# A change to a kernel

A Trainium2 kernel in Tile. Each change is traced through the code before it is run; then its result is given, and at the end why.

## The inputs

From the reference program:

~~~python
D_MODEL = 1024
BATCH = 1
SEQ = 128
DEPTH = 2
DEC_BATCH = 1
DEC_SEQ = 256
PAST_LEN = 128
GRID_W = 64
HA = 4
DK_A = 64
DV_A = 64
WA = HA * DK_A
HB = 4
DQK_B = 32
DV_B = 64
WB = HB * 2 * DQK_B
HC = 4
DK_C = 64
DV_C = 64
WC = HC * DK_C
HD = 4
DK_D = 64
DV_D = 64
WD = HD * DK_D
N_BRANCH = 4
BRANCH_W = 256
FFN_DIM = 2816
SHORT_CONV = 3
CHUNK = 64
Q_BLOCK = 128
ROPE_BASE = 10000.0
EPS = 1e-6
N_MOD = 9
IN_SIZES = (WA, WA, WA, WA, 2 * HA, 2 * HA,
            WB, WB, HB * DV_B,
            WC, WC, WC, WC, 2 * HC, 2 * HC,
            WD, WD, WD, WD,
            N_BRANCH * D_MODEL)
N_IN = sum(IN_SIZES)
kernel_name = 'hybrid_diffusion_trunk_step'
~~~

## The kernel

This version passes the check below. Parts that the changes do not touch are left out, as marked.

~~~python
import math
from contextlib import ExitStack, contextmanager
import concourse.bass as bass
import concourse.tile as tile
from concourse import mybir
F32 = mybir.dt.float32
F32R = mybir.dt.float32r
I32 = mybir.dt.int32
AF = mybir.ActivationFunctionType
ALU = mybir.AluOpType
AX = mybir.AxisListType.X
PSUM = bass.MemoryType.PSUM
DRAM = bass.MemoryType.DRAM
D = 1024
T = 384
TP = 128
KD = 8
FF = 2816
KF = 22
EPS = 1e-6
RANGES = ((0, 128), (128, 384))
C_AQ, C_AK, C_AV, C_AZ = 0, 256, 512, 768
# ... lines 23 to 27 left out
C_MERGE = 3872
K_ID, K_UF, K_UB, K_LF, K_LB, K_REL, K_PF, K_PB, K_SEL = [128 * i for i in range(9)]
# ... lines 30 to 35 stand in the diff
    i = np.arange(128)
    c = np.zeros((128, NCONST), np.float32)
    c[:, K_ID:K_ID + 128] = np.eye(128)
# ... lines 39 to 53 left out
    ar = ((t // 64).astype(f32)[:, None] * freqs).astype(f32)
    ac = ((t % 64).astype(f32)[:, None] * freqs).astype(f32)
    cos32 = np.concatenate([np.cos(ar), np.cos(ar), np.cos(ac), np.cos(ac)], 1)
    sin32 = np.concatenate([-np.sin(ar), np.sin(ar), -np.sin(ac), np.sin(ac)], 1)
    rope = np.stack([np.tile(cos32, (1, 8)), np.tile(sin32, (1, 8))], 1).astype(f32)
    rope = np.ascontiguousarray(rope.reshape(2, 128, 2, 256).transpose(1, 0, 2, 3))
# ... lines 60 to 65 stand in the diff
        self.I, self.O = ins, outs
        self.cst_ap, self.rope_ap = cst, rope
        self.es = ExitStack()
    def pool(self, name, bufs=1, space=None, **kw):
        if space is None:
            return self.tc.tile_pool(name=name, bufs=bufs, reuse_waits="tile", **kw)
        return self.tc.tile_pool(name=name, bufs=bufs, space=space, **kw)
    def open_base(self):
        e = self.es.enter_context
        self.const = e(self.pool("const"))
        self.wp = e(self.pool("wp"))
# ... lines 77 to 82 stand in the diff
    def mmps(self, n=T, name="mm"):
        return self.pm.tile([128, n], F32, tag="mm", name=name)
    def mxps(self, shape, name="mx"):
        return self.px.tile(shape, F32, tag="mx", name=name)
    def newton(self, out, src, scale, eps, n):
# ... lines 88 to 92 left out
        for _ in range(3):
# ... lines 94 to 96 left out
    def split_unit(self, src, shape):
        nc = self.nc
        hi = self.wp.tile(shape, F32R, tag="whi", name="whi", bufs=3)
        lo = self.wp.tile(shape, F32R, tag="wlo", name="wlo", bufs=3)
        nc.scalar.copy(hi, src)
        nc.vector.tensor_tensor(lo, src, hi.bitcast(F32), op=ALU.subtract)
        return hi, lo
    def load_raw(self, ap, shape):
        raw = self.wp.tile(shape, F32, tag="raw", name="raw", bufs=3)
        self.nc.sync.dma_start(raw, ap)
        return raw
    def wcols(self, w, c0, n=256):
        return self.load_raw(w[:, c0:c0 + n].rearrange("(k p) n -> p k n", p=128), [128, KD, n])
    def mm3(self, ps, w, x, start, stop):
        nc = self.nc
        nc.tensor.matmul(ps, w[0], x[0], start=start, stop=False)
        nc.tensor.matmul(ps, w[0], x[1], start=False, stop=False)
        nc.tensor.matmul(ps, w[1], x[0], start=False, stop=stop)
    def block(self, ps, w, x, nk=KD):
        for k in range(nk):
            self.mm3(ps, (w[0][:, k], w[1][:, k]), (x[0][:, k], x[1][:, k]), k == 0, k == nk - 1)
    def setup(self):
        nc, I = self.nc, self.I
        self.cst = self.const.tile([128, NCONST], F32, name="cst")
        nc.sync.dma_start(self.cst, self.cst_ap)
        self.xT = self.wp.tile([128, KD, T], F32, tag="xy", name="xT", bufs=1)
# ... lines 123 to 129 stand in the diff
            cp = self.mxps([128, 16])
            nc.tensor.transpose(cp, crow, self.k(K_ID)[0:16, 0:16])
            nc.scalar.activation(out=self.cond, in_=cp, func=AF.Silu)
            for l in range(2):
                rows = ip.tile([128, 128], F32, name=f"rows{l}")
                nc.scalar.dma_start(rows[R_G:R_G + 24], I["norm_g"][l].rearrange("n (k p) -> (n k) p", p=128))
                nc.scalar.dma_start(rows[R_B:R_B + 72], I["b_ada"][l].rearrange("(m p) -> m p", p=128))
                nc.scalar.dma_start(rows[R_CV:R_CV + 18], I["dn_conv_w"][l].rearrange("t (k p) -> (t k) p", p=128))
                for i, nm in enumerate(("dn_norm_g", "da_norm_g", "ml_norm_g", "ret_norm_g")):
                    nc.scalar.dma_start(
                        rows[R_NG + i:R_NG + i + 1].rearrange("o (r d) -> o r d", r=2),
                        I[nm][l:l + 1].unsqueeze(1).to_broadcast([1, 2, 64]),
# ... lines 142 to 152 left out
            for b in range(3):
                xr = ip.tile([128, D], F32, tag="xr", name="xr", bufs=2)
                nc.sync.dma_start(xr, I["x_prompt"][0] if b == 0 else I["x_sample"][0, 128 * (b - 1):128 * b])
                for hf in range(2):
                    tp = self.mxps([128, 4, 128])
                    for kk in range(4):
                        c0 = (hf * 4 + kk) * 128
                        nc.tensor.transpose(tp[:, kk], xr[:, c0:c0 + 128], self.k(K_ID))
                    nc.vector.tensor_copy(self.xT[:, 4 * hf:4 * hf + 4, 128 * b:128 * b + 128], tp)
    def ada_rows(self, l, mod, p):
        nc = self.nc
        cond = self.cond.rearrange("p (s k) -> p k s", s=2)
        row = p.tile([2, D], F32, tag="mrow", name="mrow", bufs=2)
        for hf in range(2):
            ps = self.pm.tile([2, 512], F32, tag="mm", name="arow")
            for j in range(2):
                raw = self.wcols(self.I["w_ada"][l], mod * D + 512 * hf + 256 * j)
                for kk in range(KD):
                    nc.tensor.matmul(ps[:, 256 * j:256 * j + 256], cond[:, kk], raw[:, kk],
                                     start=(kk == 0 and j == 0), stop=(kk == KD - 1 and j == 1))
            nc.scalar.copy(row[:, 512 * hf:512 * hf + 512], ps)
        tp = self.mxps([128, 8, 2])
        for kk in range(KD):
            nc.tensor.transpose(tp[:, kk], row[:, 128 * kk:128 * kk + 128], self.k(K_ID)[0:2, 0:2])
        b = self.prm[l][:, R_B + 8 * mod:R_B + 8 * mod + 8]
        nc.vector.tensor_tensor(self.mods[l][:, :, 8 * mod:8 * mod + 8].rearrange("p s k -> p k s"), tp,
                                b.unsqueeze(2).to_broadcast([128, 8, 2]), op=ALU.add)
    def ada(self, l, mod):
        nc = self.nc
        xa = self.wp.tile([128, 2, 32], F32, tag="xa", name="xa", bufs=2)
        for j in range(4):
            raw = self.wcols(self.I["w_ada"][l], mod * D + 256 * j)
            acc = [self.wp.tile([128, 256], F32, tag="acc", name="acc", bufs=4) for _ in range(2)]
# ... lines 186 to 190 left out
                t = self.wp.tile([128, 256], F32, tag="acc", name="acct", bufs=4)
# ... lines 192 to 194 left out
                tr = self.wp.tile([128, 256], F32, tag="acc", name="accr", bufs=4)
# ... lines 196 to 200 left out
        ps = self.mxps([128, 2, 8])
# ... lines 202 to 213 left out
    def sq_begin(self):
        self.sqacc = self.wp.tile([128, T], F32, tag="sqacc", name="sqacc", bufs=1)
        self.sqn = 0
# ... lines 217 to 234 left out
        ps = self.mxps([128, 3])
# ... lines 236 to 247 left out
            t = self.wp.tile([128, T], F32, tag="nt", name="nt", bufs=2)
# ... lines 249 to 257 left out
    def gates(self, l, n, f):
        g = self.small.tile([128, 2, 8], F32, tag="gt", name="gt")
        self.nc.vector.tensor_scalar_mul(g, self.mods[l][:, :, (3 * n + 2) * 8:(3 * n + 3) * 8], f)
        return g
    def resid(self, g, d, ps):
        nc = self.nc
        for s, (a, e) in enumerate(RANGES):
            nc.vector.scalar_tensor_tensor(
                self.xT[:, d, a:e], ps[:, a:e], g[:, s, d:d + 1], self.xT[:, d, a:e], op0=ALU.mult, op1=ALU.add
            )
        self.sq_add(d)
    def ffn(self, l, i, jobs):
        nc, I = self.nc, self.I
        g = None
# ... lines 272 to 320 stand in the diff
            w = self.split_unit(raw[:, :, 128 * m:128 * m + 128], [128, KD, 128])
            ps = self.mmps()
            self.block(ps, w, self.h)
            evac(m, ps)
    def proj_tm(self, l, c0, evac):
        raw = self.wcols(self.I["w_in"][l], c0)
        w = [self.split_unit(raw[:, 4 * m:4 * m + 4], [128, 4, 256]) for m in range(2)]
        for b in range(3):
            ps = self.mmps(256)
            for k in range(KD):
# ... lines 331 to 334 left out
                self.nc.tensor.matmul(ps, xl, hi, start=False, stop=(k == KD - 1))
            evac(b, ps)
    def proj_gates(self, l, raw=None):
        nc = self.nc
        raw = self.wp.tile([128, KD, 128], F32, tag="raw", name="raw", bufs=3)
        nc.vector.memset(raw, 0.0)
        wi = self.I["w_in"][l].rearrange("(k p) n -> p k n", p=128)
        for i, c0 in enumerate((C_BETA, C_ALPHA, C_CI, C_CF)):
            nc.sync.dma_start(raw[:, :, 32 * i:32 * i + 8], wi[:, :, c0:c0 + 8])
        w = self.split_unit(raw, [128, KD, 128])
        ps = self.mmps()
        self.block(ps, w, self.h)
# ... lines 347 to 356 stand in the diff
        nc.vector.tensor_tensor(ov, ov, r.unsqueeze(2).to_broadcast([128, 12, 64]), op=ALU.mult)
        gc = self.prm[l][:, R_NG + m:R_NG + m + 1] if gcol is None else gcol
        out = self.bp.tile([128, 2, T], F32, tag="br", name="br", bufs=4)
        for f in range(2):
            tp = self.mxps([128, T])
            for b in range(3):
                nc.tensor.transpose(tp[:, 128 * b:128 * b + 128], o[:, b, 128 * f:128 * f + 128], self.k(K_ID))
            if gate is None:
                nc.vector.tensor_scalar_mul(out[:, f], tp, gc)
            else:
                nc.vector.scalar_tensor_tensor(out[:, f], tp, gc, gate[:, f], op0=ALU.mult, op1=ALU.mult)
# ... lines 368 to 374 stand in the diff
    def log1p_exp_neg(self, out, e, shape):
        nc = self.nc
        z = self.small.tile(shape, F32, tag="lz%d" % len(shape), name="lz")
        q = self.small.tile(shape, F32, tag="lq%d" % len(shape), name="lq")
# ... lines 379 to 397 left out
    def gate_stage(self, l, keep, p):
        nc, I = self.nc, self.I
# ... lines 400 to 406 left out
        tp = self.mxps([128, 3, 128])
        for b in range(3):
            nc.tensor.transpose(tp[:, b], grow[:, 128 * b:128 * b + 128], self.k(K_ID))
        gt = p.tile([128, 3, 4, 8], F32, tag="gtok", name="gtok")
# ... lines 411 to 455 left out
        be = p.tile([36, 3], F32, tag="be", name="be")
# ... lines 457 to 467 left out
        mr = p.tile([36, T], F32, tag="mr", name="mr")
# ... lines 469 to 528 left out
    def mix_ret(self, l, p):
        nc, I = self.nc, self.I
# ... lines 531 to 562 left out
        self.proj_fm(l, C_DK, lambda m, ps: nc.scalar.mul(kT[:, m], ps, 0.125))
        self.proj_tm(l, C_DV, lambda b, ps: nc.scalar.copy(v[:, b], ps))
        self.proj_fm(l, C_DG, lambda m, ps: self.silu_gate(p, gate[:, m], ps))
        qx = p.tile([128, 2, 2, 2, 128], F32, name="rqx")
        for d in range(2):
            for a in range(2):
                nc.gpsimd.tensor_tensor(qx[:, d, a], qT[:, a, 128:T].rearrange("p (b t) -> p b t", b=2),
                                        qd[:, d, a].unsqueeze(1).to_broadcast([128, 2, 128]), op=ALU.mult)
        kx = {}
        def kscaled(b, ds):
            tp = self.mxps([128, 256])
# ... lines 574 to 580 stand in the diff
        def outer(b, d):
            ps = self.mxps([128, 2, 2, 64])
            for a in range(2):
                nc.tensor.matmul(fl(ps[:, a]), kx[b, d][:, 128 * a:128 * a + 128], v[:, b, 128 * a:128 * a + 128],
                                 start=(a == 0), stop=(a == 1))
# ... lines 586 to 592 stand in the diff
                    hs = slice(64 * r, 64 * r + 64)
                    ts = slice(128 * b, 128 * b + 128)
                    nc.tensor.matmul(ps[:, a], kT[hs, a, ts], qT[hs, a, ts], start=(a == 0), stop=(a == 1))
                nc.vector.tensor_tensor(at[:, r::2], ps, dm[:, 0, r::2], op=ALU.mult)
            ps = self.mxps([128, 256])
            first = True
            if state:
                for d in range(2):
                    for a in range(2):
                        nc.tensor.matmul(ps[:, 128 * a:128 * a + 128], qx[:, d, a, b - 1], fl(state[d][:, d, a]),
# ... lines 603 to 619 left out
        attend(2, (S1, S))
        attend(0, None)
# ... lines 622 to 628 stand in the diff
                nc.sync.dma_start(self.O["new_ret"][0, l, d].rearrange("(a r) k v -> r k a v", r=2)[r], t[hs])
        return self.finish(p, l, 3, o, gate)
    def mix_mlstm(self, l, p):
        nc, I = self.nc, self.I
        mb = p.tile([128, 2, 4, T], F32, name="mb")
        for d in range(2):
            nc.sync.dma_start(mb[:, d], self.scrM[d].unsqueeze(0).to_broadcast([128, 4, T]))
        sip = self.pair_rows(p, self.scrS, "sip")
        S = self.load_states(p, I["state_mlstm_C"][0, l], 65, "cs0", I["state_mlstm_n"][0, l])
# ... lines 638 to 657 left out
        for b in (1, 2, 0):
            for d in range(2):
                ts = slice(128 * b, 128 * b + 128)
                for h in range(4):
                    nc.vector.tensor_scalar(mb[:, d, h, ts], mb[:, d, h, ts], self.av[:, d, b, h:h + 1], 0.0,
                                            op0=ALU.subtract, op1=ALU.max)
                nc.scalar.activation(out=mb[:, d, :, ts], in_=mb[:, d, :, ts], func=AF.Exp, scale=-1.0)
                nc.gpsimd.tensor_tensor(mb[:, d, :, ts], mb[:, d, :, ts],
                                        self.k((K_UF, K_UB)[d]).unsqueeze(1).to_broadcast([128, 4, 128]), op=ALU.mult)
        kx = {}
        def kscaled(b, ds):
            tp = self.mxps([128, 256])
# ... lines 670 to 676 stand in the diff
        def outer(b, d):
            ps = self.mxps([128, 2, 2, 65])
            for a in range(2):
                nc.tensor.matmul(fl(ps[:, a]), kx[b, d][:, 128 * a:128 * a + 128], fl(v[:, b, 2 * a:2 * a + 2]),
# ... lines 681 to 696 left out
        def attend(b, state):
# ... lines 698 to 705 left out
            for d in range(2):
# ... lines 707 to 713 left out
                for h in range(4):
                    nc.tensor.matmul(ps[:, h], mb[:, d, h, ts], v[:, b, h], start=first, stop=(h == 3))
# ... lines 716 to 721 left out
                ov = o[:, b].rearrange("p (h d) -> p h d", h=4)
                db = dn.unsqueeze(2).to_broadcast([128, 4, 64])
# ... lines 724 to 730 stand in the diff
        attend(2, (S1, S))
        attend(0, None)
# ... lines 733 to 739 stand in the diff
                nc.sync.dma_start(self.O["new_mlstm_C"][0, l, d].rearrange("(a r) k v -> r k a v", r=2)[r], t[hs, :, 0:64])
                nc.sync.dma_start(self.O["new_mlstm_n"][0, l, d].rearrange("(a r) (k o) -> r k a o", r=2, o=1)[r],
                                  t[hs, :, 64:65])
        return self.finish(p, l, 2, o, gate)
    def mix_attn(self, l, p):
        nc, I = self.nc, self.I
        lam0 = 0.8 - 0.6 * math.exp(-0.3 * l)
# ... lines 747 to 749 left out
        nc.sync.dma_start(gn[:, 0], I["da_qn_g"][l:l + 1].to_broadcast([128, 32]))
# ... lines 751 to 768 left out
        self.proj_tm(l, C_BK, lambda b, ps: nc.scalar.copy(x[b][:, 1], ps))
        self.proj_tm(l, C_BV, lambda b, ps: nc.scalar.copy(v[:, b], ps))
# ... lines 771 to 774 left out
        tp = self.mxps([128, 2, 128])
        for a in range(2):
            nc.tensor.transpose(tp[:, a], fl(ck[:, 2 * a:2 * a + 2]), self.k(K_ID))
        nc.scalar.copy(kTs[:, :, 0:128], tp)
        ss = p.tile([128, 3, 16], F32, name="bss")
# ... lines 780 to 786 stand in the diff
            xg = xf.rearrange("p (g d) -> p g d", d=32)
            nc.vector.tensor_tensor(xg, xg, rr[:, b].unsqueeze(2).to_broadcast([128, 16, 32]), op=ALU.mult)
            for i in range(2):
                xi = x[b][:, i].rearrange("p (g d) -> p g d", d=32)
                nc.gpsimd.tensor_tensor(xi, xi, gn[:, i].unsqueeze(1).to_broadcast([128, 8, 32]), op=ALU.mult)
            if b == 0:
# ... lines 793 to 799 stand in the diff
                        x[b][:, i].rearrange("p (g a e) -> p g a e", a=2, e=8)[:, :, ::-1],
                        rope[:, b - 1, 1].rearrange("p (g a e) -> p g a e", a=2, e=8), op=ALU.mult)
                nc.gpsimd.tensor_tensor(x[b], x[b], rope[:, b - 1, 0].unsqueeze(1).to_broadcast([128, 2, 256]), op=ALU.mult)
                nc.gpsimd.tensor_tensor(x[b], x[b], t, op=ALU.add)
            tp = self.mxps([128, 4, 128])
            for i in range(4):
                nc.tensor.transpose(tp[:, i], xf[:, 128 * i:128 * i + 128], self.k(K_ID))
# ... lines 807 to 810 left out
        for b in (1, 2, 0):
            kb = (0,) if b == 0 else (3, 1, 2)
            n = 128 * len(kb)
            for h in range(4):
                a, r = h // 2, h % 2
                es, rs = [], self.small.tile([128, 2], F32, tag="bsum", name="bsum")
                for i in range(2):
                    hs = slice(64 * r + 32 * i, 64 * r + 32 * i + 32)
                    ps = self.mxps([128, n])
                    nc.tensor.matmul(ps, qT[hs, b, a], (kTp if b == 0 else kTs)[hs, a], start=True, stop=True,
                                     tile_position=(64 * r + 32 * i, 0))
# ... lines 822 to 828 stand in the diff
                nc.vector.tensor_tensor(rs[:, 1:2], rs[:, 1:2], nlam, op=ALU.mult)
                nc.vector.tensor_scalar_mul(es[1], es[1], rs[:, 1:2])
                nc.vector.scalar_tensor_tensor(es[0], es[0], rs[:, 0:1], es[1], op0=ALU.mult, op1=ALU.add)
# ... lines 832 to 880 stand in the diff
                nc.sync.dma_start(
                    W[:, d, b],
                    self.scrA[4 * d:4 * d + 4, 128 * b:128 * b + 128].unsqueeze(0).to_broadcast([128, 4, 128]))
# ... lines 884 to 889 left out
        for d in range(2):
            for b in range(3):
                nc.vector.tensor_tensor(kd[:, d, b], W[:, d, b, :, 127 if d == 0 else 0], self.cg(d, b), op=ALU.subtract)
# ... lines 893 to 895 left out
        for d in range(2):
# ... lines 897 to 903 stand in the diff
        self.newton(rr.rearrange("p b g -> p (b g)"), ss.rearrange("p b g -> p (b g)"), 1.0, EPS, 24)
        nc.vector.tensor_scalar_mul(rr[:, :, 0:4], rr[:, :, 0:4], 0.125)
        kq = p.tile([128, 3, 2, 2, 128], F32, name="akq")
        for b in range(3):
            g = qk[b].rearrange("p (g d) -> p g d", d=64)
            nc.vector.tensor_tensor(g, g, rr[:, b].unsqueeze(2).to_broadcast([128, 8, 64]), op=ALU.mult)
            tp = self.mxps([128, 2, 2, 128])
            for i in range(4):
                nc.tensor.transpose(tp[:, i % 2, 1 - i // 2], qk[b][:, 128 * i:128 * i + 128], self.k(K_ID))
            nc.scalar.copy(kq[:, b], tp)
# ... lines 914 to 925 left out
        for b in range(3):
            for r in range(2):
                ps = self.mxps([128, 2, 2, 128])
                hs = slice(64 * r, 64 * r + 64)
                for a in range(2):
                    nc.tensor.matmul(fl(ps[:, a]), kq[hs, b, a, 0], fl(kq[hs, b, a]), start=(a == 0), stop=(a == 1))
# ... lines 932 to 937 left out
        s1 = self.dr.tile([24, 4, 32, 32], F32, tag="scr1", name="scr1")
        s2 = self.dr.tile([24, 4, 32, 32], F32, tag="scr2", name="scr2")
        Zu = Z.rearrange("p d b h t -> p (d b h) t")
# ... lines 941 to 967 stand in the diff
            nc.sync.dma_start(R[qs, :, qs], s2[:, q].rearrange("u i j -> i u j"))
        R = R.rearrange("p (d b h) t -> p d b h t", d=2, b=3)
        for d in range(2):
            for b in range(3):
                nc.gpsimd.tensor_tensor(Z[:, d, b], Z[:, d, b],
                                        self.k((K_LF, K_LB)[d]).unsqueeze(1).to_broadcast([128, 4, 128]), op=ALU.mult)
                nc.gpsimd.tensor_tensor(W[:, d, b], W[:, d, b],
                                        self.k((K_UF, K_UB)[d]).unsqueeze(1).to_broadcast([128, 4, 128]), op=ALU.mult)
        S = self.load_states(p, I["state_delta"][0, l], 64, "as0")
# ... lines 977 to 979 left out
        seen = set()
# ... lines 981 to 988 stand in the diff
            for h in range(4):
                nc.tensor.matmul(gp[:, h], Z[:, d, b, h], R[:, d, b, h], start=(h == 0), stop=(h == 3))
            nc.scalar.copy(Z[:, d, b], gp)
            if state is not None:
                ps = self.mxps([128, 256])
                for a in range(2):
                    nc.tensor.matmul(ps[:, 128 * a:128 * a + 128], kq[:, b, a, 0], fl(state[:, d, a]),
                                     start=(a == 0), stop=(a == 1))
                nc.vector.tensor_tensor(h4(x0), h4(ps), eg[:, d, b].unsqueeze(2).to_broadcast([128, 4, 64]), op=ALU.mult)
                nc.vector.tensor_tensor(x, x, x0, op=ALU.subtract)
            ps = self.mxps([128, 256])
# ... lines 1000 to 1006 stand in the diff
                ps = self.mxps([128, 256])
# ... lines 1008 to 1014 stand in the diff
            if state is not None:
                for a in range(2):
                    nc.tensor.matmul(ps[:, 128 * a:128 * a + 128], qx[:, d, a, 128 * b - 128:128 * b], fl(state[:, d, a]),
# ... lines 1018 to 1025 left out
            else:
                nc.scalar.copy(o[:, b], ps)
# ... lines 1028 to 1034 stand in the diff
            for a in range(2):
                nc.tensor.matmul(fl(ps[:, a]), kx[:, 128 * a:128 * a + 128], x[:, 128 * a:128 * a + 128],
# ... lines 1037 to 1046 left out
        for d in range(2):
            step(2 - d, d, S1)
# ... lines 1049 to 1060 stand in the diff
        nc.scalar.copy(br[0], o)
        nc.vector.tensor_tensor(br[1], o, br[0].bitcast(F32), op=ALU.subtract)
        raws = [self.load_raw(I["w_branch"][l, m, :, 512 * i:512 * i + 512].rearrange("(k p) n -> p k n", p=128),
                              [128, 2, 512]) for i in range(2)]
        for j in range(4):
            rg = self.wcols(I["w_in"][l], C_MERGE + 1024 * m + 256 * j)
            if j % 2 == 0:
                wb = self.split_unit(raws[j // 2], [128, 2, 512])
            for q in range(2):
                d = 2 * j + q
                w = self.split_unit(rg[:, :, 128 * q:128 * q + 128], [128, KD, 128])
                ps = self.mmps(name="mg")
                self.block(ps, w, self.h)
                s = self.wp.tile([128, T], F32, tag="nt", name="mgs", bufs=2)
                nc.scalar.activation(out=s, in_=ps, func=AF.Tanh, scale=0.5)
                pb = self.mmps(name="pb")
                c = slice(128 * (d % 4), 128 * (d % 4) + 128)
                for kk in range(2):
                    self.mm3(pb, (wb[0][:, kk, c], wb[1][:, kk, c]), (br[0][:, kk], br[1][:, kk]), kk == 0, kk == 1)
# ... lines 1080 to 1083 left out
                    nc.gpsimd.tensor_tensor(y[:, d], y[:, d], s, op=ALU.add)
    def mixers(self, l):
# ... lines 1086 to 1106 stand in the diff
            hi = self.wp.tile([128, KD, T], F32R, tag="hhi", name="yhi", bufs=1)
            lo = self.wp.tile([128, KD, T], F32R, tag="hlo", name="ylo", bufs=1)
            for k in range(KD):
                nc.scalar.copy(hi[:, k], y[:, k])
                nc.vector.tensor_tensor(lo[:, k], y[:, k], hi[:, k].bitcast(F32), op=ALU.subtract)
            self.xT = self.wp.tile([128, KD, T], F32, tag="xy", name="xT", bufs=1)
            nc.sync.dma_start(self.xT, xs)
            self.sq_begin()
            for j in range(4):
                raw = self.wcols(self.I["w_out"][l], 256 * j)
                for q in range(2):
                    w = self.split_unit(raw[:, :, 128 * q:128 * q + 128], [128, KD, 128])
                    ps = self.mmps(name="wo")
                    self.block(ps, w, (hi, lo))
# ... lines 1121 to 1127 stand in the diff
                    tp = self.mxps([128, 4, 128])
                    for kk in range(4):
                        nc.tensor.transpose(tp[:, kk], self.xT[:, 4 * hf + kk, 128 * b:128 * b + 128], self.k(K_ID))
                    nc.scalar.copy(t[:, 512 * hf:512 * hf + 512], fl(tp))
                nc.sync.dma_start(self.O["yp"][0] if b == 0 else self.O["ys"][0, 128 * (b - 1):128 * b], t)
    def run(self):
        with self.es:
            self.open_base()
            self.setup()
# ... lines 1137 to 1145 stand in the diff
                    jobs = self.ada_jobs(0, range(2, 9))
                else:
                    jobs = self.ada_jobs(1, range(5, 9))
                self.ffn(l, 0, jobs)
# ... lines 1150 to 1152 left out
                self.ffn(l, 1, self.ada_jobs(1, range(5)) if l == 0 else iter(()))
            self.store()
_INS = ["x_prompt", "x_sample", "cache_diff_k", "cache_diff_v", "state_delta", "state_mlstm_C", "state_mlstm_n",
        "state_mlstm_m", "state_ret", "c", "c_ctx", "w_ada", "b_ada", "norm_g", "ffn_w_gate", "ffn_w_up",
# ... lines 1157 to 1179 left out
~~~

## The check

Each version is built for the chip and then run in the instruction-level simulator with its race detector on. The run must end, and the outputs must be finite and agree with the reference within bounds. A version can fail by a data race, a semaphore race, a deadlock, NaN or inf, wrong values, a read of memory that it has not written, or a refusal by the build. The simulator fills memory that was never written with NaN and refuses most reads of bytes that still belong to an earlier tile. Tile gives a tile its slot at its first write; tiles of one tag take their slots in the order in which the code first writes them, while other ready work may be reordered; a deadlock over slots is found when the kernel is built. The race detector takes semaphore waits and drains, with what follows from them, as order. Queue order serves between TensorE's matmuls and transposes, except in the row-tile case below; on another engine it does not order a compute instruction's write after an earlier compute instruction's read, whatever the distance. It also counts as data races, when nothing orders them, two engines on one PSUM bank and 32-partition quadrant, reads included; two matmuls from different row tiles of one tiling mode into one bank and quadrant; and two Pool instructions in which different Q7 cores both read or both write the same 16 partitions, the cores being counted from each operand's start partition. A wait on an engine's compute instruction covers its earlier compute instructions. Most reads of SBUF or PSUM bytes last written under another tensor's name are refused, padding included.

## Change 1, to the kernel above

~~~diff
--- before.py
+++ after.py
@@ -30,6 +30,7 @@
 K_KP = K_SEL + 512
 K_ONE = K_KP + 2
 NCONST = K_ONE + 2
+RING, NT1, NT2 = 1024 * 80, 8, 4
 R_G, R_B, R_CV, R_NG, R_RT, R_N = 0, 24, 96, 114, 118, 122
 def host_constants():
     import numpy as np
@@ -60,6 +61,15 @@
     return c, rope
 def fl(ap):
     return ap.rearrange("p a b -> p (a b)")
+class Ring:
+    def __init__(self, pool, size, temps):
+        self.r = pool.ring(size)
+        self.temps = temps
+    def tmp(self, shape, name):
+        k = 1 if math.prod(shape[1:]) <= 256 else 2
+        return self.temps.tile(shape, F32, tag=f"t{k}", name=name, bufs=(0, NT1, NT2)[k])
+    def tile(self, shape, dt, tag=None, name=None, bufs=None):
+        return self.r.tile(shape, dt, name=name)
 class Trunk:
     def __init__(self, tc, ins, outs, cst, rope):
         self.tc, self.nc = tc, tc.nc
@@ -77,6 +87,9 @@
         self.small = e(self.pool("small", bufs=2))
         self.pm = e(self.pool("pm", bufs=4, space=PSUM))
         self.px = e(self.pool("px", bufs=4, space=PSUM))
+        self.ring = Ring(e(self.pool("ring")), RING, e(self.pool("temps")))
+        self.bp = e(self.pool("bp"))
+        self.gp = e(self.pool("gp"))
         self.dr = e(self.tc.tile_pool(name="dr", bufs=2, space=DRAM))
     def k(self, off, n=128):
         return self.cst[:, off:off + n]
@@ -123,7 +136,8 @@
         self.prm = {}
         self.cond = self.const.tile([128, 16], F32, name="cond")
         self.mods = {}
-        with self.pool("ini", bufs=1) as ip:
+        ip = self.ring
+        if True:
             crow = ip.tile([16, 128], F32, name="crow")
             nc.scalar.dma_start(crow[0:8], I["c_ctx"].rearrange("(k p) -> k p", p=128))
             nc.scalar.dma_start(crow[8:16], I["c"].rearrange("o (k p) -> (o k) p", p=128))
@@ -272,49 +286,49 @@
         def hook(n):
             for _ in range(n):
                 next(jobs, None)
-        with self.pool("ffn", bufs=1) as fp:
-            hh = fp.tile([128, KF, T], F32R, name="hh")
-            hl = fp.tile([128, KF, T], F32R, name="hl")
-            for j in range(KF // 2):
-                rg = self.wcols(I["ffn_w_gate"][l, i], 256 * j)
-                ru = self.wcols(I["ffn_w_up"][l, i], 256 * j)
-                for m in range(2):
-                    f = 2 * j + m
-                    wg = self.split_unit(rg[:, :, 128 * m:128 * m + 128], [128, KD, 128])
-                    wu = self.split_unit(ru[:, :, 128 * m:128 * m + 128], [128, KD, 128])
-                    pg = self.mmps(name="pg")
-                    self.block(pg, wg, self.h)
-                    pu = self.mmps(name="pu")
-                    self.block(pu, wu, self.h)
-                    sg = fp.tile([128, T], F32, tag="sg", name="sg", bufs=2)
-                    nc.scalar.activation(out=sg, in_=pg, func=AF.Silu)
-                    nc.vector.tensor_tensor(sg, sg, pu, op=ALU.mult)
-                    nc.scalar.copy(hh[:, f], sg)
-                    nc.vector.tensor_tensor(hl[:, f], sg, hh[:, f].bitcast(F32), op=ALU.subtract)
-                hook(2)
-            self.sq_begin()
-            g = self.gates(l, 2 * i, 0.5)
-            for dg in range(2):
-                acc = [self.mmps(name="pd") for _ in range(4)]
-                f = 0
-                while f < KF:
-                    nf = min(4, KF - f)
-                    raw = self.load_raw(
-                        I["ffn_w_down"][l, i, 128 * f:128 * (f + nf), 512 * dg:512 * dg + 512].rearrange(
-                            "(k p) n -> p k n", p=128), [128, nf, 512])
-                    for q in range(0, nf, 2):
-                        w = self.split_unit(raw[:, q:q + 2], [128, 2, 512])
-                        for r in range(2):
-                            ff = f + q + r
-                            for d in range(4):
-                                self.mm3(acc[d], (w[0][:, r, 128 * d:128 * d + 128], w[1][:, r, 128 * d:128 * d + 128]),
-                                         (hh[:, ff], hl[:, ff]), ff == 0, ff == KF - 1)
-                    f += nf
-                    hook(1)
-                for d in range(4):
-                    self.resid(g, 4 * dg + d, acc[d])
-            for _ in jobs:
-                pass
+        hh, hl = [], []
+        for j in range(KF // 2):
+            rg = self.wcols(I["ffn_w_gate"][l, i], 256 * j)
+            ru = self.wcols(I["ffn_w_up"][l, i], 256 * j)
+            for m in range(2):
+                f = 2 * j + m
+                wg = self.split_unit(rg[:, :, 128 * m:128 * m + 128], [128, KD, 128])
+                wu = self.split_unit(ru[:, :, 128 * m:128 * m + 128], [128, KD, 128])
+                pg = self.mmps(name="pg")
+                self.block(pg, wg, self.h)
+                pu = self.mmps(name="pu")
+                self.block(pu, wu, self.h)
+                sg = self.wp.tile([128, T], F32, tag="nt", name="sg", bufs=2)
+                nc.scalar.activation(out=sg, in_=pg, func=AF.Silu)
+                nc.vector.tensor_tensor(sg, sg, pu, op=ALU.mult)
+                hh.append(self.ring.tile([128, T], F32R, name="hh"))
+                hl.append(self.ring.tile([128, T], F32R, name="hl"))
+                nc.scalar.copy(hh[f], sg)
+                nc.vector.tensor_tensor(hl[f], sg, hh[f].bitcast(F32), op=ALU.subtract)
+            hook(2)
+        self.sq_begin()
+        g = self.gates(l, 2 * i, 0.5)
+        for dg in range(2):
+            acc = [self.mmps(name="pd") for _ in range(4)]
+            f = 0
+            while f < KF:
+                nf = min(4, KF - f)
+                raw = self.load_raw(
+                    I["ffn_w_down"][l, i, 128 * f:128 * (f + nf), 512 * dg:512 * dg + 512].rearrange(
+                        "(k p) n -> p k n", p=128), [128, nf, 512])
+                for q in range(0, nf, 2):
+                    w = self.split_unit(raw[:, q:q + 2], [128, 2, 512])
+                    for r in range(2):
+                        ff = f + q + r
+                        for d in range(4):
+                            self.mm3(acc[d], (w[0][:, r, 128 * d:128 * d + 128], w[1][:, r, 128 * d:128 * d + 128]),
+                                     (hh[ff], hl[ff]), ff == 0, ff == KF - 1)
+                f += nf
+                hook(1)
+            for d in range(4):
+                self.resid(g, 4 * dg + d, acc[d])
+        for _ in jobs:
+            pass
     def proj_fm(self, l, c0, evac):
         raw = self.wcols(self.I["w_in"][l], c0)
         for m in range(2):
@@ -347,10 +361,11 @@
         return ps
     def finish(self, p, l, m, o, gate, gcol=None):
         nc = self.nc
-        sq = p.tile([128, 3, 256], F32, tag="s3", name="sq")
-        nc.scalar.activation(out=sq, in_=o, func=AF.Square)
         ss = self.small.tile([128, 12], F32, tag="fss", name="fss")
-        nc.vector.tensor_reduce(ss, sq.rearrange("p b (h d) -> p (b h) d", d=64), axis=AX, op=ALU.add)
+        for b in range(3):
+            sq = p.tmp([128, 256], "sq")
+            nc.scalar.activation(out=sq, in_=o[:, b], func=AF.Square)
+            nc.vector.tensor_reduce(ss[:, 4 * b:4 * b + 4], sq.rearrange("p (h d) -> p h d", d=64), axis=AX, op=ALU.add)
         r = self.small.tile([128, 12], F32, tag="fr", name="fr")
         self.newton(r, ss, 1.0 / 64, EPS, 12)
         ov = o.rearrange("p b (h d) -> p (b h) d", d=64)
@@ -368,7 +383,7 @@
         return out
     def silu_gate(self, p, dst, ps):
         nc = self.nc
-        t = p.tile([128, T], F32, tag="s3", name="sgt")
+        t = p.tmp([128, T], "sgt")
         nc.scalar.activation(out=t, in_=ps, func=AF.Tanh, scale=0.5)
         nc.scalar.mul(dst, ps, 0.5)
         nc.vector.scalar_tensor_tensor(dst, t, 1.0, dst, op0=ALU.add, op1=ALU.mult)
@@ -574,7 +589,7 @@
             for a in range(2):
                 nc.tensor.transpose(tp[:, 128 * a:128 * a + 128], kT[:, a, 128 * b:128 * b + 128], self.k(K_ID))
             for d in ds:
-                t = p.tile([128, 256], F32, tag="kx", name="kx", bufs=2)
+                t = p.tmp([128, 256], "kx")
                 nc.vector.tensor_tensor(t.rearrange("p (h d) -> p h d", h=4), tp.rearrange("p (h d) -> p h d", h=4),
                                         kd[:, d].unsqueeze(2).to_broadcast([128, 4, 64]), op=ALU.mult)
                 kx[b, d] = t
@@ -586,7 +601,7 @@
             return ps
         o = p.tile([128, 3, 256], F32, name="ro")
         def attend(b, state):
-            at = p.tile([128, 4, 128], F32, tag="rat", name="rat", bufs=1)
+            at = p.tmp([128, 4, 128], "rat")
             for r in range(2):
                 ps = self.mxps([128, 2, 128])
                 for a in range(2):
@@ -622,7 +637,7 @@
         kscaled(0, (0, 1))
         for d in range(2):
             ps = outer(0, d)
-            t = p.tile([128, 2, 64], F32, tag="rso", name="rso", bufs=2)
+            t = p.tmp([128, 2, 64], "rso")
             for r in range(2):
                 hs = slice(64 * r, 64 * r + 64)
                 nc.vector.tensor_copy(t[hs], ps[hs, :, r])
@@ -670,7 +685,7 @@
             for a in range(2):
                 nc.tensor.transpose(tp[:, 128 * a:128 * a + 128], kT[:, a, 128 * b:128 * b + 128], self.k(K_ID))
             for d in ds:
-                t = p.tile([128, 256], F32, tag="ckx", name="ckx", bufs=2)
+                t = p.tmp([128, 256], "ckx")
                 nc.vector.tensor_tensor(t.rearrange("p (h d) -> p h d", h=4), tp.rearrange("p (h d) -> p h d", h=4),
                                         wks[:, d, b].unsqueeze(2).to_broadcast([128, 4, 64]), op=ALU.mult)
                 kx[b, d] = t
@@ -724,7 +739,7 @@
                 if d == 0:
                     nc.vector.tensor_tensor(ov, ps[:, :, 0:64], db, op=ALU.mult)
                 else:
-                    t = p.tile([128, 4, 64], F32, tag="cot", name="cot", bufs=2)
+                    t = p.tmp([128, 4, 64], "cot")
                     nc.vector.tensor_tensor(t, ps[:, :, 0:64], db, op=ALU.mult)
                     nc.gpsimd.tensor_tensor(ov, ov, t, op=ALU.add)
         attend(1, (S, S1))
@@ -733,7 +748,7 @@
         kscaled(0, (0, 1))
         for d in range(2):
             ps = outer(0, d)
-            t = p.tile([128, 2, 65], F32, tag="cso", name="cso", bufs=2)
+            t = p.tmp([128, 2, 65], "cso")
             for r in range(2):
                 hs = slice(64 * r, 64 * r + 64)
                 nc.vector.tensor_copy(t[hs], ps[hs, :, r])
@@ -780,7 +795,7 @@
         rr = p.tile([128, 3, 16], F32, name="brr")
         for b in (1, 2, 0):
             xf = fl(x[b])
-            sq = p.tile([128, 512], F32, tag="bsq", name="bsq", bufs=1)
+            sq = p.tmp([128, 512], "bsq")
             nc.scalar.activation(out=sq, in_=xf, func=AF.Square)
             nc.vector.tensor_reduce(ss[:, b], sq.rearrange("p (g d) -> p g d", d=32), axis=AX, op=ALU.add)
             self.newton(rr[:, b], ss[:, b], 1.0 / 32, EPS, 16)
@@ -793,7 +808,7 @@
                 nc.sync.dma_start(self.O["new_diff_k"][0, l].rearrange("h t d -> t h d"),
                                   x[0][:, 1].rearrange("p (h d) -> p h d", h=4))
             else:
-                t = p.tile([128, 2, 256], F32, tag="brt", name="brt", bufs=1)
+                t = p.tmp([128, 2, 256], "brt")
                 for i in range(2):
                     nc.vector.tensor_tensor(
                         t[:, i].rearrange("p (g a e) -> p g a e", a=2, e=8),
@@ -822,7 +837,7 @@
                     mx = self.small.tile([128, 1], F32, tag="bmx", name="bmx")
                     nc.vector.tensor_reduce(mx, ps, axis=AX, op=ALU.max)
                     nc.vector.tensor_scalar_mul(mx, mx, -scale)
-                    e = p.tile([128, n], F32, tag=f"be{i}", name="be", bufs=2)
+                    e = p.tmp([128, n], "be")
                     nc.scalar.activation(out=e, in_=ps, func=AF.Exp, bias=mx, scale=scale, accum_out=rs[:, i:i + 1])
                     es.append(e)
                 nc.vector.reciprocal(rs, rs)
@@ -832,49 +847,48 @@
                 tp = self.mxps([128, len(kb), 128])
                 for i in range(len(kb)):
                     nc.tensor.transpose(tp[:, i], es[0][:, 128 * i:128 * i + 128], self.k(K_ID))
-                pT = p.tile([128, len(kb), 128], F32, tag="bpT", name="bpT", bufs=2)
+                pT = p.tmp([128, len(kb), 128], "bpT")
                 nc.scalar.copy(pT, tp)
                 op = self.mxps([128, 64])
                 for i, kk in enumerate(kb):
                     nc.tensor.matmul(op, pT[:, i], v[:, kk, 64 * h:64 * h + 64], start=(i == 0), stop=(i == len(kb) - 1))
                 nc.scalar.copy(o[:, b, 64 * h:64 * h + 64], op)
         return self.finish(p, l, 1, o, None, gcol)
-    def mix_delta(self, l, p, es):
+    def mix_delta(self, l, p):
         nc, I = self.nc, self.I
         z = p.tile([128, 2, T], F32, name="az")
         cw = self.prm[l][:, R_CV:R_CV + 18].rearrange("p (t f) -> p t f", t=3)
         qk = [p.tile([128, 512], F32, name=f"aqk{b}") for b in range(3)]
         v = p.tile([128, 3, 256], F32, name="av_")
-        with self.pool("aconv", bufs=1) as cp:
-            ys = {}
-            def conv(f, ps):
-                x = cp.tile([128, 388], F32, tag="ax", name="ax", bufs=3)
-                nc.gpsimd.memset(x[:, 0:1], 0.0)
-                nc.gpsimd.memset(x[:, 129:131], 0.0)
-                nc.gpsimd.memset(x[:, 387:388], 0.0)
-                nc.scalar.copy(x[:, 1:129], ps[:, 0:128])
-                nc.scalar.copy(x[:, 131:387], ps[:, 128:T])
-                y = cp.tile([128, 386], F32, tag="ay", name="ay", bufs=6)
-                nc.vector.tensor_scalar_mul(y, x[:, 0:386], cw[:, 0, f:f + 1])
-                nc.vector.scalar_tensor_tensor(y, x[:, 1:387], cw[:, 1, f:f + 1], y, op0=ALU.mult, op1=ALU.add)
-                nc.vector.scalar_tensor_tensor(y, x[:, 2:388], cw[:, 2, f:f + 1], y, op0=ALU.mult, op1=ALU.add)
-                nc.scalar.activation(out=y, in_=y, func=AF.Silu)
-                ys[f] = y
-            self.proj_fm(l, C_AQ, lambda m, ps: conv(m, ps))
-            self.proj_fm(l, C_AK, lambda m, ps: conv(2 + m, ps))
-            self.proj_fm(l, C_AV, lambda m, ps: conv(4 + m, ps))
-            self.proj_fm(l, C_AZ, lambda m, ps: self.silu_gate(p, z[:, m], ps))
-            for b in range(3):
-                c0 = 0 if b == 0 else 130 + 128 * (b - 1)
-                tp = self.mxps([128, 4, 128])
-                for f in range(4):
-                    nc.tensor.transpose(tp[:, f], ys[f][:, c0:c0 + 128], self.k(K_ID))
-                nc.scalar.copy(qk[b], fl(tp))
-                tp = self.mxps([128, 2, 128])
-                for f in range(2):
-                    nc.tensor.transpose(tp[:, f], ys[4 + f][:, c0:c0 + 128], self.k(K_ID))
-                nc.scalar.copy(v[:, b], fl(tp))
-        p = es.enter_context(self.pool("ma2"))
+        ys = {}
+        def conv(f, ps):
+            x = p.tile([128, 388], F32, tag="ax", name="ax", bufs=3)
+            nc.gpsimd.memset(x[:, 0:1], 0.0)
+            nc.gpsimd.memset(x[:, 129:131], 0.0)
+            nc.gpsimd.memset(x[:, 387:388], 0.0)
+            nc.scalar.copy(x[:, 1:129], ps[:, 0:128])
+            nc.scalar.copy(x[:, 131:387], ps[:, 128:T])
+            y = p.tile([128, 386], F32, tag="ay", name="ay", bufs=6)
+            nc.vector.tensor_scalar_mul(y, x[:, 0:386], cw[:, 0, f:f + 1])
+            nc.vector.scalar_tensor_tensor(y, x[:, 1:387], cw[:, 1, f:f + 1], y, op0=ALU.mult, op1=ALU.add)
+            nc.vector.scalar_tensor_tensor(y, x[:, 2:388], cw[:, 2, f:f + 1], y, op0=ALU.mult, op1=ALU.add)
+            nc.scalar.activation(out=y, in_=y, func=AF.Silu)
+            ys[f] = y
+        self.proj_fm(l, C_AQ, lambda m, ps: conv(m, ps))
+        self.proj_fm(l, C_AK, lambda m, ps: conv(2 + m, ps))
+        self.proj_fm(l, C_AV, lambda m, ps: conv(4 + m, ps))
+        self.proj_fm(l, C_AZ, lambda m, ps: self.silu_gate(p, z[:, m], ps))
+        for b in range(3):
+            c0 = 0 if b == 0 else 130 + 128 * (b - 1)
+            tp = self.mxps([128, 4, 128])
+            for f in range(4):
+                nc.tensor.transpose(tp[:, f], ys[f][:, c0:c0 + 128], self.k(K_ID))
+            nc.scalar.copy(qk[b], fl(tp))
+            tp = self.mxps([128, 2, 128])
+            for f in range(2):
+                nc.tensor.transpose(tp[:, f], ys[4 + f][:, c0:c0 + 128], self.k(K_ID))
+            nc.scalar.copy(v[:, b], fl(tp))
+        yield
         W = p.tile([128, 2, 3, 4, 128], F32, name="aW")
         for d in range(2):
             for b in range(3):
@@ -897,7 +911,7 @@
             nc.vector.tensor_tensor(eg[:, d], eg[:, d], self.beta[:, :, 4 * d:4 * d + 4], op=ALU.mult)
         ss = p.tile([128, 3, 8], F32, name="ass")
         for b in range(3):
-            sq = p.tile([128, 512], F32, tag="asq", name="asq", bufs=1)
+            sq = p.tmp([128, 512], "asq")
             nc.scalar.activation(out=sq, in_=qk[b], func=AF.Square)
             nc.vector.tensor_reduce(ss[:, b], sq.rearrange("p (g d) -> p g d", d=64), axis=AX, op=ALU.add)
         rr = p.tile([128, 3, 8], F32, name="arr")
@@ -941,27 +955,23 @@
         for q in range(4):
             qs = slice(32 * q, 32 * q + 32)
             nc.sync.dma_start(s1[:, q].rearrange("u i j -> i u j"), Zu[qs, :, qs])
-        with self.pool("inv") as ip:
-            M = ip.tile([112, 32, 32], F32, name="aM")
-            X = ip.tile([112, 32, 32], F32, name="aX")
-            P = ip.tile([112, 32, 32], F32, name="aP")
-            nc.gpsimd.memset(M, 0.0)
-            nc.gpsimd.memset(X, 0.0)
-            nc.gpsimd.memset(X.rearrange("p a b -> p (a b)")[:, ::33], 1.0)
-            nc.sync.dma_start(M[0:48], s1[0:12].rearrange("u q i j -> (u q) i j"))
-            nc.sync.dma_start(P[64:112], s1[12:24].rearrange("u q i j -> (u q) i j"))
-            nc.vector.tensor_copy(M[64:112], P[64:112].rearrange("p i j -> p j i"))
-            Pf = P.rearrange("p a b -> p (a b)")
-            for r in range(1, 32):
-                pr = Pf[:, 0:r * r].rearrange("p (c k) -> p c k", c=r)
-                nc.vector.tensor_tensor(pr, X[:, 0:r, 0:r].rearrange("p k c -> p c k"),
-                                        M[:, r, 0:r].unsqueeze(1).to_broadcast([112, r, r]), op=ALU.mult)
-                nc.vector.tensor_reduce(X[:, r, 0:r], pr, axis=AX, op=ALU.add, negate=True)
-            nc.vector.tensor_copy(M[0:48], X[0:48].rearrange("p i j -> p j i"))
-            nc.sync.dma_start(s2[0:12].rearrange("u q i j -> (u q) i j"), M[0:48])
-            nc.sync.dma_start(s2[12:24].rearrange("u q i j -> (u q) i j"), X[64:112])
-        rp = es.enter_context(self.pool("ar"))
-        R = rp.tile([128, 24, 128], F32, name="aR")
+        R = p.tile([128, 24, 128], F32, name="aR")
+        M, X, P = (fl(R)[0:112, 1024 * i:1024 * i + 1024].rearrange("p (a b) -> p a b", a=32) for i in range(3))
+        nc.gpsimd.memset(M, 0.0)
+        nc.gpsimd.memset(X, 0.0)
+        nc.gpsimd.memset(X.rearrange("p a b -> p (a b)")[:, ::33], 1.0)
+        nc.sync.dma_start(M[0:48], s1[0:12].rearrange("u q i j -> (u q) i j"))
+        nc.sync.dma_start(P[64:112], s1[12:24].rearrange("u q i j -> (u q) i j"))
+        nc.vector.tensor_copy(M[64:112], P[64:112].rearrange("p i j -> p j i"))
+        Pf = P.rearrange("p a b -> p (a b)")
+        for r in range(1, 32):
+            pr = Pf[:, 0:r * r].rearrange("p (c k) -> p c k", c=r)
+            nc.vector.tensor_tensor(pr, X[:, 0:r, 0:r].rearrange("p k c -> p c k"),
+                                    M[:, r, 0:r].unsqueeze(1).to_broadcast([112, r, r]), op=ALU.mult)
+            nc.vector.tensor_reduce(X[:, r, 0:r], pr, axis=AX, op=ALU.add, negate=True)
+        nc.vector.tensor_copy(M[0:48], X[0:48].rearrange("p i j -> p j i"))
+        nc.sync.dma_start(s2[0:12].rearrange("u q i j -> (u q) i j"), M[0:48])
+        nc.sync.dma_start(s2[12:24].rearrange("u q i j -> (u q) i j"), X[64:112])
         nc.gpsimd.memset(R, 0.0)
         for q in range(4):
             qs = slice(32 * q, 32 * q + 32)
@@ -981,8 +991,8 @@
         def h4(ap):
             return ap.rearrange("p (h d) -> p h d", h=4)
         def step(b, d, state):
-            x0 = p.tile([128, 256], F32, tag="ax0", name="ax0", bufs=2)
-            x = p.tile([128, 256], F32, tag="axx", name="axx", bufs=2)
+            x0 = p.tmp([128, 256], "ax0")
+            x = p.tmp([128, 256], "axx")
             nc.vector.tensor_tensor(h4(x), h4(v[:, b]),
                                     self.beta[:, b, 4 * d:4 * d + 4].unsqueeze(2).to_broadcast([128, 4, 64]), op=ALU.mult)
             gp = self.mxps([128, 4, 128])
@@ -1000,7 +1010,7 @@
             for h in range(4):
                 nc.tensor.matmul(ps[:, 64 * h:64 * h + 64], R[:, d, b, h], x[:, 64 * h:64 * h + 64],
                                  start=(h == 0), stop=(h == 3))
-            x0 = p.tile([128, 256], F32, tag="ax0", name="ax0", bufs=2)
+            x0 = p.tmp([128, 256], "ax0")
             nc.scalar.copy(x0, ps)
             x = x0
             for _ in range(3):
@@ -1008,7 +1018,7 @@
                 for h in range(4):
                     nc.tensor.matmul(ps[:, 64 * h:64 * h + 64], Z[:, d, b, h], x[:, 64 * h:64 * h + 64],
                                      start=(h == 0), stop=(h == 3))
-                x = p.tile([128, 256], F32, tag="axx", name="axx", bufs=2)
+                x = p.tmp([128, 256], "axx")
                 nc.vector.tensor_tensor(x, x0, ps, op=ALU.subtract)
             ps = self.mxps([128, 256])
             first = True
@@ -1028,7 +1038,7 @@
                 seen.add(b)
             return x
         def update(b, d, x):
-            kx = p.tile([128, 256], F32, tag="akx", name="akx", bufs=2)
+            kx = p.tmp([128, 256], "akx")
             nc.vector.tensor_tensor(h4(kx), h4(qk[b][:, 256:512]), kd[:, d, b].unsqueeze(2).to_broadcast([128, 4, 64]),
                                     op=ALU.mult)
             ps = self.mxps([128, 2, 2, 64])
@@ -1049,12 +1059,12 @@
         for d in range(2):
             x = step(0, d, None)
             ps = update(0, d, x)
-            t = p.tile([128, 2, 64], F32, tag="aso", name="aso", bufs=2)
+            t = p.tmp([128, 2, 64], "aso")
             for r in range(2):
                 hs = slice(64 * r, 64 * r + 64)
                 nc.vector.tensor_copy(t[hs], ps[hs, :, r])
                 nc.sync.dma_start(self.O["new_delta"][0, l, d].rearrange("(a r) k v -> r k a v", r=2)[r], t[hs])
-        return self.finish(p, l, 0, o, z)
+        yield self.finish(p, l, 0, o, z)
     def merge(self, l, m, o, y, first):
         nc, I = self.nc, self.I
         br = [self.bp.tile([128, 2, T], F32R, tag=f"br{i}", name="brs", bufs=1) for i in range(2)]
@@ -1086,21 +1096,18 @@
         nc = self.nc
         with ExitStack() as es:
             e = es.enter_context
-            self.bp = e(self.pool("bp"))
-            gp = e(self.pool("gp"))
             xs = self.dr.tile([128, KD, T], F32, tag="xs", name="xs", bufs=1)
             nc.sync.dma_start(xs, self.xT)
             y = self.wp.tile([128, KD, T], F32, tag="xy", name="y", bufs=1)
-            with self.pool("gt") as p:
-                self.gate_stage(l, gp, p)
+            p = self.ring
+            self.gate_stage(l, self.gp, p)
             br = {}
-            with self.pool("mr") as p, self.pool("mc") as p2:
-                br[3] = self.mix_ret(l, p)
-                br[2] = self.mix_mlstm(l, p2)
-            with self.pool("mb") as p:
-                br[1] = self.mix_attn(l, p)
-            with self.pool("ma") as p, ExitStack() as es2:
-                br[0] = self.mix_delta(l, p, es2)
+            br[3] = self.mix_ret(l, p)
+            br[2] = self.mix_mlstm(l, p)
+            A = self.mix_delta(l, p)
+            next(A)
+            br[1] = self.mix_attn(l, p)
+            br[0] = next(A)
             for i, m in enumerate((3, 2, 1, 0)):
                 self.merge(l, m, br[m], y, i == 0)
             g = self.gates(l, 1, 0.5)
@@ -1121,7 +1128,8 @@
                     self.resid(g, 2 * j + q, ps)
     def store(self):
         nc = self.nc
-        with self.pool("fin", bufs=2) as fp:
+        fp = self.ring
+        if True:
             for b in range(3):
                 t = fp.tile([128, D], F32, tag="fo", name="fo")
                 for hf in range(2):
@@ -1137,9 +1145,8 @@
             self.sq_begin()
             for k in range(KD):
                 self.sq_add(k)
-            with self.pool("ar0") as p:
-                for m in range(2):
-                    self.ada_rows(0, m, p)
+            for m in range(2):
+                self.ada_rows(0, m, self.ring)
             for l in range(2):
                 self.norm(l, 0)
                 if l == 0:
~~~

### Trace

1. Hunks in order.
- Constants: `RING, NT1, NT2 = 1024 * 80, 8, 4`.
- New class `Ring`: `tile` drops tag and bufs and takes space from `pool.ring(size)`. `tmp` uses tags `t1` (8 slots) and `t2` (4 slots).
- `open_base`: pools `ring`, `temps`, `bp` and `gp` are now open for the whole kernel.
- `setup`: pool `ini` becomes the ring.
- `ffn`: `hh`, `hl` become 22 ring tiles each, and `sg` moves to wp tag `nt`.
- `finish`: Square and reduce per block b into `ss[:, 4*b:4*b+4]`.
- `silu_gate`, `kx`, `rat`, `rso`, `ckx`, `cot`, `cso`, `bsq`, `brt`, `be`, `bpT`, `asq`, `ax0`, `axx`, `akx`, `aso` become temps.
- `mix_delta`: a generator that yields after the conv part. M, X and P become views of R.
- `mixers`: all four mixers share the ring, with the delta conv part before attention.
- `store` and `ada_rows` use the ring.

2. `finish`. The old reduce gave column b*4+h. The new one writes 4b..4b+3 from the four heads of block b: 0..3, 4..7, 8..11. All 12 columns are written before `newton` reads `ss`. Same values.

3. `tmp` shapes. [128,256] gives product 256, so k=1 and 1024 B. [128,T]=384, [128,4,128]=512, [128,2,256] and [128,3,128] give k=2, at most 2048 B. [128,2,65]=130 goes to t1. `bufs=(0, 8, 4)[k]` indexes correctly. Temps take 8*1024 + 4*2048 = 16384 B.

4. Can temps deadlock? In `step`, x0 and x are held over the three refinement trips. Each trip's new x is followed by its last read one trip later, so about three t1 slots are live, then `akx`. In attention for b=1, n=384: es[0], es[1] and pT are t2, three of four slots. The next head's e waits on work that needs no later temp. In mix_ret/mix_mlstm, `kscaled` with both directions holds two t1 slots per block. Some call lines are left out, but even three blocks of two give six of eight. No cycle appears in the printed lines.

5. R views. `fl(R)[0:112, 1024*i : 1024*i+1024]` for i=0,1,2 covers 3072 elements, and R has 24*128=3072. In bounds. M rows 48:64 come from the memset. P rows 0:64 are not loaded, but the loop's first instruction writes `pr` on all 112 partitions before the reduce reads it. At r=31, 961 ≤ 1024 elements are used. P[64:112] is copied transposed to M before P is overwritten. The later `memset(R, 0.0)` must follow both s2 stores, which read M and X. It names the same tile R, so the access history carries that dependency. Operands of `tensor_tensor` all start at partition 0. Legal.

6. FFN. Each `hh[f]` is [128,384] at 1536 B. 44 tiles make 67584 B, below 81920. `hh[f]` with f=2j+m matches append order 0..21, and down-projection reads `hh[ff]` up to 21. `sg` in `nt` has two slots and is dead after `hl`. Closes on those lines.

7. Generator. `next(A)` runs to the bare `yield`; the second `next(A)` returns the finished branch. `p` stays the ring, since the `ma2` line is gone. Branch buffers `br` have 4 slots for 4 branches. Values hold.

8. Does the ring hold the interleaved delta? z 3072, qk 6144 and v 3072 (12288 B) live from before attention until the last `update` and `finish`. Attention then takes about x 6144, v 4096, kTs 3072, kTp 1024, qT 3072, ck 1024, rope 4096, o 3072 and small ones, near 26 KB. Delta's rest takes W, Z and R at 12288 each, kq 6144, qx 4096, o 3072 and states of 2048 each, near 53 KB. The sum is about 91 KB against 81920. If the ring advances strictly in order, a late tile (qx, S, o) would need z's bytes, and z is released only by `finish`, which waits on that tile: a slot cycle. Whether the ring skips live tiles is not printed, and some shapes are inferred, so this stays a serious possibility.

9. Is there SBUF space for pools that are now all open at once? Bytes per partition:
- wp: raw 3*8192=24576; whi and wlo 2*3*4096=24576; xy 12288; hhi and hlo 24576; nt 3072; acc 4096; sqacc 1536; xa 512. Sum 95232.
- ring 81920, temps 16384: running total 193536.
- bp: br 4*3072 plus br0, br1 at 3072 each = 18432: 211968.
- const: cst with NCONST = 1024+512+2+2 = 1540, thus 6160: 218128.

The SBUF page of the Trainium skill gives 224 KiB active less 16 KiB of descriptor scratch, about 208 KiB = 212992 B. The printed tiles alone exceed that by 5136 B, before `gp`, `small`, mods and prm are counted.

10. Does anything offset the sum? Previously `bp`, `gp` and mixer pools closed before `ffn` opened, so the peaks did not add. Now `open_base` opens them with no close until `es` ends, and `self.wp` drops no tag. If ring size counts bytes per partition, as 67584 B of FFN tiles in 1024*80 implies, the excess remains. In a build that does not reserve the scratch, 229376 B would hold it; no printed line removes that reservation.

11. Weighing. The arithmetic of the values and the R aliasing close. Two capacity faults remain: total SBUF beyond 208 KiB, which follows from printed shapes, and a ring cycle over z, qk and v, which depends on the ring's allocation rule. The space refusal is independent of schedule and is ranked first, with the slot deadlock second. The forecast is that the build will refuse the kernel for lack of space.

Verdict before the run: the build refuses it (chance of passing: 30 in 100).

### Result

The version deadlocked.

~~~text
DeadlockException: Deadlock detected!
Tile xT_8116 (needed by I-8117, InstDMACopy from kernel.py::1120) is waiting for a slot of tag 'xy' of pool 'wp' (bufs=1); all of that tag's slots are held by y_3790.
Tile akq_6147 (needed by I-6154, InstTensorCopy from kernel.py::927) is waiting for a slot of tag 'ring_76_135' of pool 'ring' (bufs=1); live tiles on the bytes of that tag's free slots: az_4976.
Tile raw_8014 (needed by I-8015, InstDMACopy from kernel.py::119) is waiting for a slot of tag 'raw' (without tag= or offset=, a tile's tag is its name) of pool 'wp' (bufs=3); all of that tag's slots are held by raw_7758, raw_7846, raw_7928.
Tile whi_7888 (needed by I-7890, InstTensorCopy from kernel.py::114) is waiting for a slot of tag 'whi' (without tag= or offset=, a tile's tag is its name) of pool 'wp' (bufs=3); all of that tag's slots are held by whi_7762, whi_7806, whi_7848.
If the tiles on a line above must be live at the same time, raise bufs= for their tag or give some of them another tag.
If tiles on the same bytes must be live at the same time, give one of them other bytes, for example with offset= or a larger ring window.
  line 1184, in kernel: build(nc, {n: a.shape for n, a in arrays.items()})
  line 1175, in build: with tile.TileContext(nc) as tc:
~~~

## Trying a fix

Step 8 found this fault. The message's `akq_6147` waits for ring bytes held by `az_4976`, which `finish` reads last, after `akq`. The waits on `xy`, `raw` and `whi` follow. The long-lived `z`, `qk` and `v` must be placed after attention; the six `ay` may cross it.

~~~diff
--- before.py
+++ after.py
@@ -857,8 +857,5 @@
     def mix_delta(self, l, p):
         nc, I = self.nc, self.I
-        z = p.tile([128, 2, T], F32, name="az")
         cw = self.prm[l][:, R_CV:R_CV + 18].rearrange("p (t f) -> p t f", t=3)
-        qk = [p.tile([128, 512], F32, name=f"aqk{b}") for b in range(3)]
-        v = p.tile([128, 3, 256], F32, name="av_")
         ys = {}
         def conv(f, ps):
@@ -878,4 +875,8 @@
         self.proj_fm(l, C_AK, lambda m, ps: conv(2 + m, ps))
         self.proj_fm(l, C_AV, lambda m, ps: conv(4 + m, ps))
+        yield
+        z = p.tile([128, 2, T], F32, name="az")
+        qk = [p.tile([128, 512], F32, name=f"aqk{b}") for b in range(3)]
+        v = p.tile([128, 3, 256], F32, name="av_")
         self.proj_fm(l, C_AZ, lambda m, ps: self.silu_gate(p, z[:, m], ps))
         for b in range(3):
@@ -889,5 +890,4 @@
                 nc.tensor.transpose(tp[:, f], ys[4 + f][:, c0:c0 + 128], self.k(K_ID))
             nc.scalar.copy(v[:, b], fl(tp))
-        yield
         W = p.tile([128, 2, 3, 4, 128], F32, name="aW")
         for d in range(2):
~~~

From `z` to the end, the ring takes 12288 B for `z`, `qk` and `v`, 36864 for W, Z and R, about 13312 for kq, qx and o, and likely some thousands for states and rows. That is below 81920 even with some loss at the wrap. The `ay` tiles cross attention with a span near 58 KB. Left-out ring tiles, or the SBUF excess of step 9, could still fail it. Chance of passing: 69 in 100.

The patched version passed the check.

The run confirms that the build now finishes and the check passes; the patched version was not run on a chip. It does not confirm the forecast's ring totals, which rest partly on left-out lines, such as `qx`, `o` and attention's tiles. The patch cures the fault. The "must" of the try is too strong: the message also offers other bytes or a larger ring window. The patch gives up part of the early placement: the `C_AZ` projection and the transposes into `qk` and `v` now follow attention. Moving the first `next(A)` after `mix_attn` would give up more.

## Why change 1 failed

The deciding rule is in the message: tiles that must be live at the same time need bytes of their own. `Ring.tile` drops `tag` and `bufs`, so a tile's place depends on what the ring has handed out before it, and the window comes round to the bytes of a tile still waiting for its last reader. Before the change, `z` was in the pool `ma`, and `akq` in a second pool, `ma2`, opened beside it. Attention had its own pool `mb`, closed before `ma` was opened. No attention tile and no later tile of the delta mixer could be placed on `z`.

On a chip. The build stops while the instructions are being ordered, so no program exists and nothing reaches a chip.

The trace in hindsight. Step 8 found the fault: "a late tile (qx, S, o) would need z's bytes, and z is released only by `finish`". Step 11 then ranked it below the space refusal of step 9. The patched version settles that: it leaves the pools and `RING` as they were, so step 9's 218128 bytes stand, and it builds. The Trainium skill's SBUF page gives about 208 KiB usable; this build evidently does not enforce that figure. Step 10 saw the alternative of 229376 and set it aside for want of a printed line. The space refusal that the trace ranked first is thus in neither version.

Step 8 also compared a sum of sizes without asking what the ring passes between `z` and the blocked tile. It left out the six `ax` and six `ay` tiles, 18576 bytes before padding, although `Ring.tile` visibly ignores `bufs=3` and `bufs=6`. It also counted R ahead of the blocked tile, though `aR` is created after `akq`. It named `qx`, `S` and `o` where the message names `akq`.

To carry over. When tiles move from scoped pools into one ring, take each long-lived tile and add up the ring bytes requested from it to its last reader, its own bytes, padding and any loss at the wrap included. If that exceeds the window, a later tile comes to lie on its bytes. If the last reader depends on that later tile, the build deadlocks.
